# A change to a kernel

A Trainium2 kernel in Tile. Each change is traced through the code before it is run; then its result is given, and at the end why.

## The inputs

From the reference program:

~~~python
D_MODEL = 1024
BATCH = 1
SEQ = 1024
DEPTH = 1
GRID_W = 64
CTX_LEN = 256
NA_HEADS = 8
NA_DH = 64
NA_W = NA_HEADS * NA_DH
NA_KH = 8
NA_KW = 16
GDN_HEADS = 4
GDN_DK = 128
GDN_DV = 128
GDN_W = GDN_HEADS * GDN_DV
GDN_QKV_W = 2 * GDN_HEADS * GDN_DK + GDN_W
GDN_CHUNK = 64
CONV_K = 5
ROPE_AXIS_DIM = GDN_DK // 2
ROPE_BASE = 10000.0
EPS = 1e-6
MIX_W = NA_W + GDN_W
IN_WIDTHS = (NA_W, NA_W, NA_W, NA_W, GDN_QKV_W, GDN_W, 2 * GDN_HEADS, 2 * GDN_HEADS)
IN_DIM = sum(IN_WIDTHS)
IN_SPLITS = tuple(int(s) for s in np.cumsum(IN_WIDTHS)[:-1])
kernel_name = 'hybrid_natten_gdn_diffusion_block'
_drawn_inputs = setup_inputs
def setup_inputs(seed: int = 0) -> dict:
    key = jax.random.key(seed)
    ks = jax.random.split(key, 16)
    f32 = jnp.float32
    nrm = lambda kk, shape, s: jax.random.normal(kk, shape, f32) * s
    x = nrm(ks[0], (BATCH, SEQ, D_MODEL), 1.0)
    c = nrm(ks[1], (BATCH, D_MODEL), 1.0)
    ctx = nrm(ks[2], (BATCH, CTX_LEN, D_MODEL), 1.0)
    c_ctx = nrm(ks[3], (D_MODEL,), 1.0)
    w_ada = nrm(ks[4], (DEPTH, D_MODEL, 3 * D_MODEL), 0.5 * D_MODEL ** -0.5)
    b_ada = nrm(ks[5], (DEPTH, 3 * D_MODEL), 0.01)
    g_pre = 1.0 + nrm(ks[6], (DEPTH, D_MODEL), 0.02)
    g_post = 1.0 + nrm(ks[7], (DEPTH, D_MODEL), 0.02)
    w_in = nrm(ks[8], (DEPTH, D_MODEL, IN_DIM), D_MODEL ** -0.5)
    conv_w = nrm(ks[9], (DEPTH, CONV_K, GDN_QKV_W), CONV_K ** -0.5)
    rpb = nrm(ks[10], (DEPTH, NA_HEADS, 2 * NA_KH - 1, 2 * NA_KW - 1), 0.1)
    A_log = jnp.log(jax.random.uniform(ks[11], (DEPTH, 2, GDN_HEADS), f32, 1.0, 16.0))
    dt = jnp.exp(jax.random.uniform(ks[12], (DEPTH, 2, GDN_HEADS), f32,
                                    math.log(1e-3), math.log(1e-1)))
    dt_bias = dt + jnp.log(-jnp.expm1(-dt))
    gdn_norm_w = 1.0 + nrm(ks[13], (DEPTH, GDN_DV), 0.02)
    w_out = nrm(ks[14], (DEPTH, MIX_W, D_MODEL), MIX_W ** -0.5)
    return {'x': x, 'c': c, 'ctx': ctx, 'c_ctx': c_ctx, 'w_ada': w_ada, 'b_ada': b_ada,
            'g_pre': g_pre, 'g_post': g_post, 'w_in': w_in, 'conv_w': conv_w, 'rpb': rpb,
            'A_log': A_log, 'dt_bias': dt_bias, 'gdn_norm_w': gdn_norm_w, 'w_out': w_out}
def setup_inputs(seed=0):
    import zlib
    import numpy as np
    out = dict(_drawn_inputs(seed))
    spreads = {}
    factors = {'b_ada': 4.821, 'g_pre': 6.551, 'g_post': 8.0, 'rpb': 8.0, 'gdn_norm_w': 8.0}
    for name, (base, spread) in spreads.items():
        noise = np.random.default_rng([zlib.crc32(name.encode()), seed]).standard_normal(out[name].shape)
        drawn = base * np.exp(spread * noise) if base else spread * noise
        out[name] = jnp.asarray(drawn.astype(out[name].dtype))
    for name, factor in factors.items():
        out[name] = (out[name] * factor).astype(out[name].dtype)
    return out
~~~

## The kernel

This version passes the check below. Parts that the changes do not touch are left out, as marked.

~~~python
import math
from contextlib import ExitStack
import ml_dtypes
import numpy as np
import concourse.bass as bass
import concourse.tile as tile
from concourse import mybir
from concourse._compat import with_exitstack
F32 = mybir.dt.float32
F32R = mybir.dt.float32r
I32 = mybir.dt.int32
AF = mybir.ActivationFunctionType
ALU = mybir.AluOpType
AX = mybir.AxisListType
PSUM = bass.MemoryType.PSUM
DRAM = bass.MemoryType.DRAM
P = 128
D = 1024
S = 1024
CT = 256
KC = 8
EPS = 1e-6
NEG = -1.0e30
NCOLS = (24, 32, 32, 24)
KCOL0 = (0, 8, 24, 40)
GCOL0 = (8, 0, 0, 0)
CTYPE = (0, 1, 1, 2)
GW = 497
RPB_FRONT = 136
RPB_LEN = 136 + 3720 + 136
SKEW = RPB_LEN + 240
def host_consts():
# ... lines 33 to 36 left out
    masks = []
    a = np.arange(P) // 16
    c = np.arange(P) % 16
    for rt in range(2):
# ... lines 41 to 44 left out
        for ct in (0, 1, 3):
# ... lines 46 to 59 left out
    cr, sr, cc, sc = (f(z.astype(np.float64)).astype(np.float32)
                      for z, f in ((ar, np.cos), (ar, np.sin), (ac, np.cos), (ac, np.sin)))
# ... lines 62 to 65 left out
    return {
        "c128": np.ascontiguousarray(c128),
        "masks": np.concatenate(masks, axis=1).astype(ml_dtypes.bfloat16),
        "rope": np.ascontiguousarray(np.stack([rc, rs], axis=1)),
    }
MOFF = {}
# ... lines 72 to 76 left out
MTOT = _o
# ... lines 78 to 97 left out
def bc(ap, shape):
    return ap.to_broadcast(shape)
W_ORDER = [3, 0, 1, 2, 4, 5, 6, 7]
M_TAGS = {3: ("k", "v"), 7: ("kt", "kt")}
class K:
    def __init__(self, tc, I, out, dbg=None):
        self.tc, self.nc, self.I, self.out = tc, tc.nc, I, out
        self.dbg = dbg or {}
        self.gate = None
    def load(self, dst, src):
        r = self.nc.sync.dma_start(dst, src)
        self.last_load = r.ins.name
        if self.gate:
            self.tc.add_manual_dep(r.ins, self.gate, mybir.DependencyInfo(mybir.DependencyClass.NoSync,
                                   mybir.DependencyReason.DATA), reason="order of loads")
    def dump(self, name, ap):
        if name in self.dbg:
            self.nc.sync.dma_start(self.dbg[name], ap)
    def rsqrt(self, pool, x, n, tag):
        nc = self.nc
        y = pool.tile([P, n], F32, name=f"rq_y_{tag}", tag=f"rq_y{n}")
        t = pool.tile([P, n], F32, name=f"rq_t_{tag}", tag=f"rq_t{n}")
        nc.vector.tensor_scalar(t.bitcast(I32), x.bitcast(I32), 1, None, ALU.logical_shift_right)
        nc.vector.tensor_scalar(y.bitcast(I32), t.bitcast(I32), -1.0, float(0x5F3759DF), ALU.mult, ALU.add)
        for _ in range(3):
            nc.vector.tensor_tensor(t, y, y, ALU.mult)
            nc.vector.scalar_tensor_tensor(t, t, -0.5, x, ALU.mult, ALU.mult)
            nc.vector.scalar_tensor_tensor(y, t, 1.5, y, ALU.add, ALU.mult)
        return y
    def setup(self, ctx):
        tc, nc, I = self.tc, self.nc, self.I
        self.cp = ctx.enter_context(tc.tile_pool(name="cp", bufs=1, side="left"))
        self.dp = ctx.enter_context(tc.tile_pool(name="dp", bufs=1, space=DRAM))
        cp = self.cp
        c128 = cp.tile([P, 3 * P + 2], F32, name="c128")
# ... lines 133 to 137 left out
        self.cols = cp.tile([P, 117], F32, name="cols")
        self.gg_dram = self.dp.tile([1, D], F32, name="gg_dram")
        self.nwh = cp.tile([P, 1], F32, name="nwh")
        self.ones = cp.tile([P, 1], F32, name="ones")
        nc.gpsimd.memset(self.ones, 1.0)
    def phase0(self):
        tc, nc, I = self.tc, self.nc, self.I
        cp = self.cp
        self.hh = self.hp.tile([P, KC, S], F32R, name="hh")
        self.hl = self.hp.tile([P, KC, S], F32R, name="hl")
        self.chh = self.hp.tile([P, KC, CT], F32R, name="chh")
        self.chl = self.hp.tile([P, KC, CT], F32R, name="chl")
        np_, vp, ps = self.np, self.vp, self.ps
        self.v_dram = self.dp.tile([4, 64, 4, 512], F32, name="v_dram")
        self.gates = np_.tile([P, 10, 16], F32, name="gates")
        self.vcx = np_.tile([P, 2, 512], F32, name="vcx")
        with tc.tile_pool(name="p0", bufs=1, side="right", reuse_waits="tile") as p0:
            vt = p0.tile([P, P], F32, name="vt")
            nc.sync.dma_start(vt[:117], I["vecs"])
            pv = ps.tile([P, 512], F32, name="pv", tag="ta", bufs=3)
# ... lines 158 to 161 left out
            th = p0.tile([P, 16], F32, name="th")
            sc = self.sc = self.np.tile([P, 8, 32], F32, name="sc")
# ... lines 164 to 168 left out
            ss = p0.tile([P, 10], F32, name="ss")
            raw = p0.tile([P, KC, 512], F32, name="raw")
            xt = {}
            def load_x(t):
                x = p0.tile([P, D], F32, name=f"x{t}", tag="x", bufs=5)
                src = I["cx"][t * P:(t + 1) * P, :] if t < 2 else I["x"][(t - 2) * P:(t - 1) * P, :]
                self.load(x, src)
                sq = p0.tile([P, D], F32, name=f"sq{t}", tag="sq", bufs=1)
                nc.scalar.activation(sq, x, AF.Square, accum_out=ss[:, t:t + 1])
                xt[t] = x
            def norm_group(ts):
                n = len(ts)
                for t in ts:
                    if t not in xt:
                        load_x(t)
                var = p0.tile([P, 4], F32, name=f"var{ts[0]}", tag="var", bufs=2)
                nc.vector.tensor_scalar(var[:, :n], ss[:, ts[0]:ts[0] + n], 1.0 / D, EPS, ALU.mult, ALU.add)
                if n < 4:
                    nc.vector.memset(var[:, n:4], 1.0)
                r = self.rsqrt(p0, var, 4, f"x{ts[0]}")
                for i, t in enumerate(ts):
                    nc.vector.tensor_scalar(xt[t], xt[t], r[:, i:i + 1], None, ALU.mult)
            def turn(ts, k):
                pt = ps.tile([P, 512], F32, name=f"pt{ts[0]}_{k}", tag=("ta", "tb")[k % 2], bufs=3 - k % 2)
                for i, t in enumerate(ts):
                    nc.tensor.transpose(pt[:, i * P:(i + 1) * P], xt[t][:, k * P:(k + 1) * P], self.ident)
                return pt
            def modulate(src, hi, lo, k, w):
                m = hi.shape[-1]
                rw = raw[:, k, :m]
                nc.vector.tensor_scalar(rw, src, am[:, k, w:w + 1], ab[k // 4][:, 0, k % 4, w:w + 1],
                                        ALU.mult, ALU.add)
                nc.scalar.copy(hi, rw)
                eng = nc.gpsimd if k % 2 else nc.vector
                eng.tensor_tensor(lo, rw, hi.bitcast(F32), ALU.subtract)
# ... lines 204 to 207 left out
            am = p0.tile([P, 8, 2], F32, name="am")
            ab = []
            for hf in range(2):
                par = [ps.tile([P, 512], F32, name=f"par{hf}{n}", tag="pj", bufs=3) for n in range(2)]
                for k2 in range(4):
                    wt = p0.tile([P, 2, 2, 512], F32, name=f"wada{hf}{k2}", tag="wada", bufs=3)
# ... lines 214 to 224 left out
                rows = p0.tile([P, 2, 512], F32, name=f"rows{hf}", tag="rows", bufs=1)
                nc.vector.tensor_copy(rows[:, 0, :], par[0])
                nc.scalar.copy(rows[:, 1, :], par[1])
                pa = ps.tile([P, 512], F32, name=f"pa{hf}", tag="pj", bufs=3)[:, :16].rearrange(
# ... lines 229 to 232 left out
                abh = p0.tile([P, 2, 4, 2], F32, name=f"ab{hf}")
# ... lines 234 to 258 left out
        self.g_dram = self.dp.tile([P, SKEW], F32, name="g_dram")
        gd = self.g_dram[:, :]
# ... lines 261 to 263 left out
        self.gate = None
    def res_gate(self, cv, ps, q):
        nc, I = self.nc, self.I
        n = 256 * q
        st = lambda nm: self.wp.tile([P, 512], F32, name=nm, tag="st", bufs=4)
        acc = cv.tile([P, 256], F32, name=f"gacc{q}", tag="gacc", bufs=1)
# ... lines 270 to 284 left out
        pg = ps.tile([P, 512], F32, name=f"pg{q}", tag="ta", bufs=3)
# ... lines 286 to 289 left out
    def load_w(self, pool, c0, n, tag, bufs=(3, 4, 4), halves=2, load=None):
# ... lines 291 to 293 left out
        for kh in range(halves):
            wt = lambda c, dt, nb: pool.tile([P, 528], dt, name=f"w{c}_{tag}_{kh}", tag=f"w{c}", bufs=nb)[
# ... lines 296 to 309 left out
    def mm_chan(self, ps, w, hh, hl, t0, n, perm=False):
        nc = self.nc
        his, los = w
        for k in range(KC):
            wh, wl = his[k], los[k]
            xh, xl = hh[:, k, t0:t0 + n], hl[:, k, t0:t0 + n]
            if perm:
                xh, xl = (v.rearrange("p (a t c) -> p t a c", a=8, t=4) for v in (xh, xl))
            nc.tensor.matmul(ps, wh, xh, start=(k == 0), stop=False)
            nc.tensor.matmul(ps, wh, xl, start=False, stop=False)
            nc.tensor.matmul(ps, wl, xh, start=False, stop=(k == KC - 1))
    def mm_tok(self, ps, w, c0, n, xsel):
        nc = self.nc
        his, los = w
        for k in range(KC):
            wh, wl = his[k][:, c0:c0 + n], los[k][:, c0:c0 + n]
            xh, xl = xsel(k)
            nc.tensor.matmul(ps, xh, wh, start=(k == 0), stop=False)
            nc.tensor.matmul(ps, xl, wh, start=False, stop=False)
            nc.tensor.matmul(ps, xh, wl, start=False, stop=(k == KC - 1))
    def nat_tok(self, t):
        return lambda k: (self.hh[:, k, t * P:(t + 1) * P], self.hl[:, k, t * P:(t + 1) * P])
    def ctx_tok(self, t):
        return lambda k: (self.chh[:, k, t * P:(t + 1) * P], self.chl[:, k, t * P:(t + 1) * P])
    def values(self, pool, w, n, tiles):
        nc = self.nc
        m = 264 if n == 0 else 248
        for t in tiles:
            sel = self.nat_tok(t - 2) if t >= 2 else self.ctx_tok(t)
            pv = self.ps.tile([P, 512], F32, name=f"pv{t}_{n}", tag="pj", bufs=3)
            self.mm_tok(pv[:, :264], w, 0, 264, sel)
            if t >= 2:
                vt = self.wp.tile([P, 512], F32, name=f"vt{t}_{n}", tag="st", bufs=4)
                nc.scalar.copy(vt[:, :m], pv[:, :m])
                r = (t - 2) % 2 * 2
                nc.sync.dma_start(self.v_dram[(t - 2) // 2, :, r:r + 2, 264 * n:264 * n + m].rearrange("c r d -> r c d"),
                                  vt[:, :m])
            else:
                nc.scalar.copy(self.vcx[:, t, 264 * n:264 * n + m], pv[:, :m])
            if n:
                nc.vector.tensor_copy(self.gates[:, t, :], pv[:, 248:264])
    def na_proj(self, ap, ps):
        nc = self.nc
        def emit(nm, src, scale, c0):
            n = src.shape[-1]
            hi = self.wp.tile([P, 512], F32R, name=f"sh_{nm}", tag="st", bufs=4)[:, :n]
            lo = self.wp.tile([P, 512], F32R, name=f"sl_{nm}", tag="st", bufs=4)[:, :n]
            nc.scalar.activation(hi, src, AF.Copy, scale=scale)
            nc.vector.scalar_tensor_tensor(lo, src, scale, hi.bitcast(F32), ALU.mult, ALU.subtract)
            nc.sync.dma_start(self.qkh_dram[rows, c0:c0 + n], hi.bitcast(F32))
            nc.sync.dma_start(self.qkl_dram[rows, c0:c0 + n], lo.bitcast(F32))
        for p in range(4):
            rows = slice(P * p, P * p + P)
            w = self.load_w(self.wp, P * p, P, f"nq{p}")
            for gr in range(2):
                pq = ps.tile([P, 512], F32, name=f"pq{p}_{gr}", tag="pj", bufs=3)
# ... lines 366 to 370 left out
            for gr in (2, 0, 1):
                n = 512 if gr < 2 else 256
                pk = ps.tile([P, 512], F32, name=f"pk{p}_{gr}", tag="pj", bufs=3)
# ... lines 374 to 380 left out
    def gate_proj(self, ap, ps, j, c0):
        nc = self.nc
        w = self.load_w(self.wp, c0, P, f"gz{j}")
        for gr in range(2):
            pz = ps.tile([P, 512], F32, name=f"pz{j}_{gr}", tag="pj", bufs=3)
            self.mm_chan(pz, w, self.hh, self.hl, 512 * gr, 512)
            z = self.wp.tile([P, 512], F32, name=f"st_z{j}{gr}", tag="st", bufs=4)
            nc.scalar.activation(z, pz, AF.Tanh, scale=0.5)
            nc.vector.scalar_tensor_tensor(z, z, 1.0, pz, ALU.add, ALU.mult)
            nc.sync.dma_start(self.z_dram[P * j:P * j + P, 512 * gr:512 * gr + 512], z)
            yield
    def na_load(self, na, p):
        nc = self.nc
        if p % 2 == 0:
            na = self.pf
        qhd, qld = self.qkh_dram[:, :], self.qkl_dram[:, :]
        kl = na.tile([P, S + CT], F32, name=f"kl{p}", tag="kl")
        self.load(kl, qld[P * p:P * p + P, S:])
        qk = []
        for hh in range(2):
            r0 = P * p + 64 * hh
            H, L = (slice(0, 64), slice(64, 128)) if hh == 0 else (slice(64, 128), slice(0, 64))
            qs = na.tile([P, S], F32, name=f"qs{p}_{hh}", tag=f"qs{hh}")
            kh = na.tile([P, S + CT], F32, name=f"kh{p}_{hh}", tag=f"kh{hh}")
            self.load(qs[H], qhd[r0:r0 + 64, :S])
            self.load(qs[L], qld[r0:r0 + 64, :S])
            self.load(kh, bass.AP(qhd.tensor, qhd.offset + r0 * (2 * S + CT) + S,
                                          [[0, 2], [2 * S + CT, 64], [1, S + CT]]))
            qk.append(tuple(tuple(v.bitcast(F32R) for v in pr) for pr in ((qs, kh), (qs[H], kl[H]))))
        return qk
    def na_attn(self, na, ps):
        nc = self.nc
        mk = na.tile([P, MTOT], mybir.dt.bfloat16, name="mk")
        self.load(mk, self.I["masks"])
        gd = self.g_dram[:, :]
        vd = self.v_dram.rearrange("n c r d -> (c r) n d")
        def load(p):
            qk = self.na_qk.pop(p) if p in self.na_qk else self.na_load(na, p)
            gts = []
            for hh in range(2):
                gt = na.tile([P, GW], F32, name=f"gt{p}_{hh}", tag="gt", bufs=3)
                base = RPB_FRONT + (2 * p + hh) * 465 + 3 * 31 + 7
                self.load(gt, bass.AP(gd.tensor, gd.offset + base, [[SKEW, P], [1, GW]]))
                gts.append(gt)
            vv = na.tile([P, 4, 4, P], F32, name=f"vv{p}", tag="vv", bufs=2)
            for ct in range(4):
                c0, n = 4 * KCOL0[ct], 4 * NCOLS[ct]
                self.load(vv[:n, ct], vd[c0:c0 + n, :, P * p:P * p + P])
            zs = na.tile([P, S], F32, name=f"zs{p}", tag="zs", bufs=1)
            self.load(zs, self.z_dram[P * p:P * p + P, :])
            return qk, gts, vv, zs
        nxt = load(0)
        for p in range(4):
            qk, gts, vv, zs = nxt
            for rt in range(2):
                sums = na.tile([P, 4, 2, 2], F32, name=f"sums{p}_{rt}", tag="sums", bufs=2)
                po = ps.tile([P, 4, P], F32, name=f"po{p}_{rt}", tag="po", bufs=1)
                for ct in range(4):
                    self.na_unit(na, ps, p, rt, ct, qk, vv, gts, mk, sums, po)
                    if p < 3 and (rt, ct) == (0, 1):
                        self.gate = self.scan_loads if p == 0 else None
                        nxt = load(p + 1)
                        self.gate = None
                    yield
                zv = zs[:, 512 * rt:512 * rt + 512].rearrange("p (a t c) -> p a t c", a=8, t=4)
                nc.vector.tensor_tensor(zv, po.rearrange("p t (a c) -> p a t c", a=8), zv, ALU.mult)
                rs = na.tile([P, 8], F32, name=f"rs{p}_{rt}", tag="rs", bufs=2)
                nc.vector.tensor_tensor(rs.rearrange("p (a b) -> p a b", a=4), sums[:, :, :, 0], sums[:, :, :, 1],
                                        ALU.add)
                nc.vector.tensor_scalar(rs, rs, 2.0, None, ALU.mult)
                nc.vector.reciprocal(rs, rs)
                rb = na.tile([P, 8, 64], F32, name=f"rb{p}_{rt}", tag="rb", bufs=1)
                nc.gpsimd.tensor_copy(rb, bc(rs.unsqueeze(2), [P, 8, 64]))
                pt = ps.tile([P, 512], F32, name=f"prt{p}_{rt}", tag="sl", bufs=2)
                for ct in range(4):
                    nc.tensor.transpose(pt[:, ct * P:(ct + 1) * P],
                                        rb[:, 2 * ct:2 * ct + 2, :].rearrange("p a b -> p (a b)"), self.ident)
                nc.vector.tensor_tensor(zv, pt.rearrange("p (t a c) -> p a t c", t=4, a=8), zv, ALU.mult)
            if p < 3:
                self.load(self.m_dram[P * p:P * p + P, :], zs)
            else:
                self.split_m(3, zs)
            if p == 2:
                self.w_out_early(self.pf, [("kl", 10), ("qs0", 8), ("qs1", 8), ("kh0", 10), ("kh1", 10)])
                self.w_out_early(self.g3, [("o", 8)])
    def w_out_early(self, pool, tags):
        for tag, n in tags:
            w = pool.tile([P, n, P], F32, name=f"wo_{tag}{len(self.wos)}", tag=tag, bufs=1 if pool is self.pf else 2).rearrange(
                "p t c -> p (t c)")
            for o in range(0, n * P - D + 1, D):
                self.wos.append(w[:, o:o + D])
                if len(self.wos) % 2 == 0:
                    self.split_w(W_ORDER[len(self.wos) // 2 - 1], *self.wos[-2:])
    def split_w(self, k, hi, lo):
        nc = self.nc
        hr, lr = hi.bitcast(F32R), lo.bitcast(F32R)
        for o in range(0, D, 512):
            raw = self.g3.tile([P, 512], F32, name=f"wor{k}_{o}", tag="wor", bufs=2)
            nc.sync.dma_start(raw, self.I["w_out"][k * P:(k + 1) * P, o:o + 512])
            nc.scalar.copy(hr[:, o:o + 512], raw)
            nc.gpsimd.tensor_tensor(lr[:, o:o + 512], raw, hi[:, o:o + 512], ALU.subtract)
        self.wo[k] = (hr, lr)
    def split_m(self, k, z):
        nc = self.nc
        hi, lo = (self.g3.tile([P, 10, P], F32, name=f"m{c}{k}", tag=tag, bufs=2).rearrange("p t c -> p (t c)")[
            :, :D] for c, tag in zip("hl", M_TAGS[k]))
        nc.scalar.copy(hi.bitcast(F32R), z)
        nc.vector.tensor_tensor(lo.bitcast(F32R), z, hi, ALU.subtract)
        self.ms[k] = (hi.bitcast(F32R), lo.bitcast(F32R))
    def na_unit(self, na, ps, p, rt, ct, qk, vv, gts, mk, sums, po):
        nc = self.nc
        u = 4 * rt + ct
        nco = NCOLS[ct]
        n, m = 12 * nco, 4 * nco
        mo = MOFF[(rt, CTYPE[ct])]
        tls, tcs = [], []
        for hh in range(2):
            gt = gts[hh]
            gv = bass.AP(gt.tensor, gt[:, (4 * (1 - rt)) * 31 + GCOL0[ct]:].offset,
                         [list(gt.ap[0]), [4 * 31, 3], [1, nco], [31, 4]])
            gm = na.tile([P, 384], F32, name=f"gm{p}_{u}_{hh}", tag="gm", bufs=2)
            nc.gpsimd.tensor_tensor(gm[:, :n].rearrange("p (n c r) -> p n c r", c=nco, r=4), gv,
                                    mk[:, mo:mo + n].rearrange("p (n c r) -> p n c r", c=nco, r=4), ALU.add)
            pcb = ps.tile([P, 512], F32, name=f"pc{p}_{u}_{hh}", tag="sc", bufs=2)
            pl = ps.tile([P, 512], F32, name=f"pl{p}_{u}_{hh}", tag="sl", bufs=2)
            pc = pcb[:, :256]
            pl3 = pl[:, :n].rearrange("p (n c r) -> p n c r", c=nco, r=4)
            for i, (a, b) in enumerate(qk[hh]):
                nc.tensor.matmul(pc, a[:, u * P:(u + 1) * P], b[:, S:S + CT], start=(i == 0), stop=(i == 1))
            for i, (a, b) in enumerate(qk[hh]):
                bv = b[:, 256 * rt:256 * rt + 768].rearrange("p (n r c) -> p n c r", c=64, r=4)[
                    :, :, KCOL0[ct]:KCOL0[ct] + nco, :]
                nc.tensor.matmul(pl3, a[:, u * P:(u + 1) * P], bv, start=(i == 0), stop=(i == 1))
            mi = na.tile([P, 1], F32, name=f"mi{p}_{u}_{hh}", tag="mi", bufs=4)
            nm = na.tile([P, 1], F32, name=f"nm{p}_{u}_{hh}", tag="nm", bufs=4)
            pt = na.tile([P, 640], F32, name=f"pt{p}_{u}_{hh}", tag="pt", bufs=3)
            nc.vector.tensor_reduce(mi, pc, AX.X, ALU.max, negate=True)
            nc.vector.tensor_tensor_reduce(pt[:, :n], pl[:, :n], gm[:, :n], -1.0, mi, ALU.add, ALU.min, nm)
            nc.scalar.activation(pt[:, :n], pt[:, :n], AF.Exp, bias=nm, scale=-1.0, accum_out=sums[:, ct, hh, 0:1])
            nc.scalar.activation(pt[:, 384:640], pc, AF.Exp, bias=nm, accum_out=sums[:, ct, hh, 1:2])
            for rc in range(3):
                nc.tensor.transpose(pl[:m, rc * P:(rc + 1) * P], pt[:, rc * m:(rc + 1) * m], self.ident)
            tl = na.tile([P, 384], F32, name=f"tl{p}_{u}_{hh}", tag="tl", bufs=4)
            nc.vector.tensor_copy(tl[:m, :], pl[:m, :384])
            tls.append(tl)
            for cc in range(2):
                nc.tensor.transpose(pc[:, cc * P:(cc + 1) * P], pt[:, 384 + cc * P:384 + (cc + 1) * P], self.ident)
            tcx = na.tile([P, 2, P], F32, name=f"tcx{p}_{u}_{hh}", tag="tcx", bufs=4)
            nc.scalar.copy(tcx.rearrange("p c q -> p (c q)"), pc)
            tcs.append(tcx)
        for rc in range(3):
            for hh in range(2):
                hb = 64 * hh
                nc.tensor.matmul(po[hb:hb + 64, ct, :], vv[:m, ct, rt + rc, hb:hb + 64], tls[hh][:m, rc * P:(rc + 1) * P],
                                 start=(rc == 0), stop=False, tile_position=(0, hb))
        for cc in range(2):
            for hh in range(2):
                hb = 64 * hh
                nc.tensor.matmul(po[hb:hb + 64, ct, :], self.vcx[:, cc, P * p + hb:P * p + hb + 64], tcs[hh][:, cc, :],
                                 start=False, stop=(cc == 1), tile_position=(0, hb))
    def phase2(self):
        tc, nc, I = self.tc, self.nc, self.I
        ps = self.ps
        with tc.tile_pool(name="cv", bufs=1, side="right", reuse_waits="tile") as cv:
            rope = cv.tile([P, 2, 8, 64], F32, name="rope")
            nc.sync.dma_start(rope, I["rope"])
            done = None
            for h in range(4):
# ... lines 549 to 557 left out
                for t0 in (0, 2, 6):
                    n = 2 if t0 == 0 else 4
                    pt = ps.tile([P, 4, P], F32, name=f"vtp{h}_{t0}", tag="tb", bufs=2)
# ... lines 561 to 563 left out
                    vs = cv.tile([P, 4, P], F32, name=f"vs{h}_{t0}", tag="tok", bufs=3)
# ... lines 565 to 571 left out
    def conv(self, cv, ps, chunk, tag, has_ctx):
        nc = self.nc
        w = self.load_w(self.wp, 2048 + P * chunk, P, f"g{tag}")
        xp = cv.tile([P, 1286], F32, name=f"xp_{tag}", tag="xp", bufs=2)
        acc = cv.tile([P, 1282], F32, name=f"acc_{tag}", tag="acc", bufs=5)
# ... lines 577 to 581 left out
        if has_ctx:
            pc = ps.tile([P, 512], F32, name=f"gpc_{tag}", tag="pj", bufs=3)
            self.mm_chan(pc[:, :CT], w, self.chh, self.chl, 0, CT)
            nc.scalar.copy(xp[:, 2:258], pc[:, :CT])
        for gr in range(2):
            pl = ps.tile([P, 512], F32, name=f"gpl_{tag}{gr}", tag="pj", bufs=3)
# ... lines 588 to 598 left out
    def col(t):
        return t * P if t < 2 else t * P + 2
    def qk_tok(self, cv, ps, h, qa, ka, rope):
        nc, col = self.nc, self.col
        kq = cv.tile([P, 18, P], F32, name=f"kq{h}", tag="kq", bufs=2)
        for which, acc in ((1, qa), (0, ka)):
            groups = ((2, 4), (6, 4)) if which else ((0, 2), (2, 4), (6, 4))
            first, m = groups[0][0], 10 - 2 * which
            ss = cv.tile([P, m], F32, name=f"ss{h}{which}", tag=f"ss{which}", bufs=2)
            pts = []
            for t0, n in groups:
                pt = ps.tile([P, 4, P], F32, name=f"tp{h}_{which}_{t0}", tag="ta", bufs=3)
                for t in range(t0, t0 + n):
                    nc.tensor.transpose(pt[:, t - t0, :], acc[:, col(t):col(t) + P], self.ident)
                for t in range(n):
                    sq = cv.tile([P, P], F32, name=f"sq{h}_{which}{t0 + t}", tag="sq", bufs=1)
# ... lines 615 to 621 left out
            for (t0, n), pt in zip(groups, pts):
                tok = cv.tile([P, 4, P], F32, name=f"tok{h}_{which}_{t0}", tag="tok", bufs=3)
                nc.vector.tensor_tensor(tok[:, :n, :], pt[:, :n, :],
                                        bc(r[:, t0 - first:t0 - first + n].unsqueeze(2), [P, n, P]), ALU.mult)
                if t0:
                    rot = cv.tile([P, 4, P], F32, name=f"rot{h}_{which}{t0}", tag="sr", bufs=2)
# ... lines 628 to 636 left out
                pb = ps.tile([P, 4, P], F32, name=f"tb{h}_{which}_{t0}", tag="tb", bufs=2)
# ... lines 638 to 645 left out
    def gate_prep(self, vp, ps):
        tc, nc, I = self.tc, self.nc, self.I
        gt = self.gates
        T = lambda nm, pool=vp: pool.tile([P, 4, 2, 10], F32, name=nm)
        cp = self.cp
        gv = lambda lo: gt[:, :, lo:lo + 8].rearrange("p t (d h) -> p h d t", d=2)
        sm = vp.tile([P, 2, 4, 2], F32, name="sm")
# ... lines 653 to 677 left out
        ea = vp.tile([P, 4, 2], F32, name="ea")
        nc.scalar.activation(ea, sm[:, 0], AF.Exp)
        nc.vector.scalar_tensor_tensor(v8(g), v8(y), -1.0, b8(ea), ALU.mult, ALU.mult)
        pg = ps.tile([P, 512], F32, name="pgc", tag="ta", bufs=3)
# ... lines 682 to 694 left out
        pgt = ps.tile([P, 512], F32, name="pgt", tag="ta", bufs=3)
        nc.tensor.transpose(pgt[:80, :P], fl(gc), self.ident)
        gct = vp.tile([80, P], F32, name="gct")
        nc.vector.tensor_copy(gct, pgt[:80, :P])
        self.gc_dram = self.dp.tile([80, P], F32, name="gc_dram")
        nc.sync.dma_start(self.gc_dram, gct)
    def delta_front(self, g3, ps, h, kq):
        nc = self.nc
        gcd = self.gc_dram[:, :]
        for t0 in range(0, 10, 2):
            em = g3.tile([P, 2, 2, P], F32, name=f"em{h}_{t0}", tag="em", bufs=2)
            nc.sync.dma_start(em, bass.AP(gcd.tensor, gcd.offset + (20 * h + t0) * P, [[0, P], [10 * P, 2], [1, 2 * P]]))
            if t0:
                eq = g3.tile([P, 2, 2, P], F32, name=f"eq{h}_{t0}", tag="eq", bufs=2)
# ... lines 709 to 716 left out
            pk = ps.tile([P, 2, 2, P], F32, name=f"pk{h}_{t0}", tag="ta", bufs=3)
# ... lines 718 to 723 left out
            pm = g3.tile([P, 2, 2, P], F32, name=f"pm{h}_{t0}", tag="pm", bufs=2)
            qe = g3.tile([P, 2, 2, P], F32, name=f"qe{h}_{t0}", tag="qe", bufs=2) if t0 else None
# ... lines 726 to 736 left out
    def inv_load(self, g3, h):
        nc = self.nc
        ab = g3.tile([80, 32, 32], F32, name=f"ab{h}", tag="ab", bufs=2)
        pd = self.pm_dram[h][:, :, :, :]
        for d in range(2):
            for b in range(4):
                r0 = 40 * d + 10 * b
                nc.sync.dma_start(ab[r0:r0 + 10], bass.AP(pd.tensor, pd.offset + 32 * b * 20 * P + d * 10 * P + 32 * b,
                                                          [[P, 10], [20 * P, 32], [1, 32]]))
        return ab
    def inv_blocks(self, g3, hs, abs_):
# ... lines 748 to 750 left out
        for h in hs:
            vb = g3.tile([80, 32, 32], F32, name=f"vb{h}", tag="vb", bufs=2)
# ... lines 753 to 756 left out
            tbs.append(g3.tile([80, 256], F32, name=f"tb{h}", tag="tb", bufs=2))
# ... lines 758 to 769 left out
        for h, vb in zip(hs, vbs):
            yd = self.dp.tile([80, 32, 32], F32, name=f"yd{h}")
# ... lines 772 to 774 left out
    def inv_merge(self, g3, ps, h, yd):
        nc = self.nc
        pm = g3.tile([P, 2, 10, P], F32, name=f"pmf{h}", tag="pm", bufs=1)
        nc.sync.dma_start(pm, self.pm_dram[h])
        vd = g3.tile([P, 2, 10, 32], F32, name=f"vd{h}", tag="vd", bufs=1)
        ld = g3.tile([P, 2, 10, 32], F32, name=f"ld{h}", tag="ld", bufs=1)
# ... lines 781 to 784 left out
        tm = g3.tile([P, 2, 10, P], F32, name=f"tm{h}", tag="tm", bufs=1)
        xo = g3.tile([P, 10, 64], F32, name=f"xo{h}", tag="xo", bufs=1)
# ... lines 787 to 796 left out
        zt = g3.tile([P, 2, 10, 32], F32, name=f"zt{h}", tag="zt", bufs=1)
        for d in range(2):
            pz = ps.tile([P, 10, 32], F32, name=f"tz{h}_{d}", tag="ta", bufs=3)
# ... lines 800 to 808 left out
        for d in range(2):
            for b in (0, 2):
                s1, s2 = slice(32 * b, 32 * b + 32), slice(32 * b + 32, 32 * b + 64)
                up = d == 0 or b == 2
                lo = d == 1 or b == 0
                if up:
                    pu = ps.tile([P, 10, 32], F32, name=f"tu{h}_{d}{b}", tag="tb", bufs=2)
                    for t in range(10):
                        nc.tensor.matmul(pu[s1, t, :], zt[s2, d, t, :], vd[s2, d, t, :], start=True, stop=True,
                                         tile_position=(32 * b + 32, 32 * b))
                    dst = tm[s1, 0, :, s2] if d == 0 else xo[s1, :, 32:64]
                    nc.vector.tensor_scalar(dst, pu[s1], -1.0, None, ALU.mult)
                if lo:
                    pl = ps.tile([P, 10, 32], F32, name=f"tl{h}_{d}{b}", tag="tb", bufs=2)
                    for t in range(10):
                        nc.tensor.matmul(pl[s2, t, :], vd[s2, d, t, :], zt[s2, d, t, :], start=True, stop=True,
                                         tile_position=(32 * b + 32, 32 * b + 32))
                    dst = tm[s2, 1, :, s1] if d == 1 else xo[s2, :, 0:32]
                    nc.vector.tensor_scalar(dst, pl[s2], -1.0, None, ALU.mult)
        yield
        z2 = g3.tile([P, 2, 10, 64], F32, name=f"z2{h}", tag="z2", bufs=1)
        A, B = slice(0, 64), slice(64, 128)
        parts = [(d, t0, 5) for t0 in (0, 5) for d in range(2)]
        for d, t0, n in parts:
            pz = ps.tile([P, 8, 64], F32, name=f"tz2{h}_{d}{t0}", tag="ta", bufs=3)
            for t in range(n):
                lo = xo[A, t0 + t, :] if d == 0 else tm[A, 1, t0 + t, A]
                nc.tensor.matmul(pz[B, t, :], pm[A, d, t0 + t, B], lo, start=True, stop=True, tile_position=(0, 64))
            nc.scalar.copy(z2[B, d, t0:t0 + n], pz[B, :n])
        yield
        for d, t0, n in parts:
            pu = ps.tile([P, 8, 64], F32, name=f"tu2{h}_{d}{t0}", tag="tb", bufs=2)
            for t in range(n):
                if d == 0:
                    nc.tensor.matmul(pu[A, t, :], z2[B, d, t0 + t, :], tm[B, 0, t0 + t, B], start=True, stop=True,
                                     tile_position=(64, 0))
                else:
                    nc.tensor.matmul(pu[B, t, :], xo[B, t0 + t, :], z2[B, d, t0 + t, :], start=True, stop=True,
                                     tile_position=(64, 64))
            if d == 0:
                nc.vector.tensor_scalar(tm[A, 0, t0:t0 + n, B], pu[A, :n], -1.0, None, ALU.mult)
            else:
                nc.vector.tensor_scalar(tm[B, 1, t0:t0 + n, A], pu[B, :n], -1.0, None, ALU.mult)
        yield
        nc.sync.dma_start(self.tm_dram[h], tm)
    def delta_scan(self, g3, ps, h):
        nc = self.nc
        tl = lambda nm, n, b: g3.tile([P, n, P], F32, name=f"{nm}{h}", tag=nm, bufs=b)
        k, v, kt_, tm, qe, eq = tl("k", 10, 2), tl("v", 10, 2), tl("kt", 10, 2), tl("tm", 20, 2), tl("qe", 16, 1), tl("eq", 16, 1)
        if h == 0:
            for c in "hl":
                self.wos.append(g3.tile([P, D], F32, name=f"w{c}7"))
        if h == 2:
            self.split_w(W_ORDER[0], *self.wos)
        for dst, src in ((k, self.k_dram[h]), (v, self.vt_dram[h]), (tm, self.tm_dram[h]), (kt_, self.kt_dram[h]),
                         (qe, self.qe_dram[h]), (eq, self.eq_dram[h])):
            r = nc.sync.dma_start(dst, src)
        if h == 0:
            self.scan_loads = r.ins.name
        if h == 3:
            self.w_out_early(g3, [("tm", 20)])
        tm, qe, eq = (w.rearrange("p (d t) c -> p d t c", d=2) for w in (tm, qe, eq))
        o = g3.tile([P, 8, P], F32, name=f"o{h}", tag="o", bufs=2)
        order = [list(range(10)), [1, 0] + list(range(9, 1, -1))]
        seen = set()
        st = [None, None]
        chain = [ps.tile([P, 512], F32, name=f"pa{h}_{d}", tag=f"pa{d}", bufs=1)[:, :P] for d in range(2)]
        for i in range(10):
            for d in range(2):
# ... lines 878 to 880 left out
                if i < 9:
                    kd = g3.tile([P, P], F32, name=f"kd{nm}", tag="kdt", bufs=3)
                    nc.scalar.activation(kd, kt_[:, t, :], AF.Copy, scale=self.kd[:, h, d, t:t + 1])
                if d == 1:
                    vb = g3.tile([P, P], F32, name=f"vb{nm}", tag="vbt", bufs=2)
# ... lines 886 to 888 left out
                if i:
                    y = g3.tile([P, P], F32, name=f"y{nm}", tag="yt", bufs=3)
# ... lines 891 to 894 left out
                vn = g3.tile([P, P], F32, name=f"vn{nm}", tag="vnt", bufs=4)
                nc.tensor.matmul(pa, tm[:, d, t, :], y, start=True, stop=True)
                if d == 0:
                    nc.scalar.activation(vn, pa, AF.Copy, scale=self.beta[:, h, 0, t:t + 1])
                else:
                    nc.scalar.copy(vn, pa)
                if i < 9:
                    nc.tensor.matmul(pa, kd, vn, start=True, stop=True)
                    sn = g3.tile([P, P], F32, name=f"s{nm}", tag=f"st{d}", bufs=3)
# ... lines 904 to 908 left out
                if t >= 2:
                    po = ps.tile([P, 4, P], F32, name=f"po{nm}", tag="os", bufs=1)
                    nc.tensor.matmul(po[:, 0, :], eq[:, d, t - 2, :], st[d], start=True, stop=False)
                    nc.tensor.matmul(po[:, 0, :], qe[:, d, t - 2, :], vn, start=False, stop=True)
                    ot = o[:, t - 2, :]
                    if t not in seen:
                        nc.scalar.copy(ot, po[:, 0, :])
                        seen.add(t)
                    else:
                        nc.vector.tensor_tensor(ot, po[:, 0, :], ot, ALU.add)
                if i < 9:
                    st[d] = sn
            yield
        self.dump(f"o{h}", o)
        zg = g3.tile([P, S], F32, name=f"zg{h}", tag="zg", bufs=1)
        nc.sync.dma_start(zg, self.z_dram[512 + P * h:512 + P * h + P, :])
        sq = g3.tile([P, P], F32, name=f"osq{h}", tag="osq", bufs=1)
        var = g3.tile([P, 8], F32, name=f"ovar{h}", tag="ovar", bufs=2)
# ... lines 927 to 931 left out
        for gr in range(2):
            pt = ps.tile([P, 4, P], F32, name=f"ot{h}_{gr}", tag="os", bufs=1)
            for t in range(4):
                nc.tensor.transpose(pt[:, t, :], o[:, 4 * gr + t, :], self.ident)
            z = zg[:, 512 * gr:512 * gr + 512]
            nc.vector.scalar_tensor_tensor(z, pt.rearrange("p t c -> p (t c)"), self.nwh, z, ALU.mult, ALU.mult)
        if h < 3:
            nc.sync.dma_start(self.m_dram[512 + h * P:512 + (h + 1) * P, :], zg)
        else:
            self.split_m(7, zg)
        yield
    def phase4(self, p4, ps, last):
        nc, I = self.nc, self.I
        g3 = self.g3
        tl = lambda c, k: p4.tile([P, D], F32, name=f"{c}{k}")
        gt = lambda tag, n: g3.tile([P, n, P], F32, name=f"fin{tag}", tag=tag, bufs=2).rearrange("p t c -> p (t c)")
        tm = gt("tm", 20)
        late = dict(zip(W_ORDER[5:], ((tm[:, :D], tm[:, D:2 * D]), (gt("k", 10)[:, :D], gt("v", 10)[:, :D]),
                                      (tl("wh", 7), tl("wl", 7)))))
        for k in W_ORDER:
            if k not in self.ms and k != 7:
                raw = p4.tile([P, D], F32, name=f"mr{k}", tag="raw", bufs=3)
# ... lines 954 to 960 left out
        ggb = p4.tile([P, D], F32, name="ggb")
        gd = self.gg_dram[:, :]
        nc.sync.dma_start(ggb, bass.AP(gd.tensor, gd.offset, [[0, P], [1, D]]))
        banks = {"sc": 2, "sl": 2, "po": 1, "pa0": 1, "pa1": 1, "os": 1}
        tags = [tag for tag, n in banks.items() for _ in range(n)]
        xs = []
        def products(py, t, n, ks):
            tt, nn = slice(t * P, (t + 1) * P), slice(512 * n, 512 * n + 512)
            for k in ks:
                (mh, ml), (wh, wl) = self.ms[k], self.wo[k]
                nc.tensor.matmul(py, mh[:, tt], wh[:, nn], start=(k == W_ORDER[0]), stop=False)
                nc.tensor.matmul(py, ml[:, tt], wh[:, nn], start=False, stop=False)
                nc.tensor.matmul(py, mh[:, tt], wl[:, nn], start=False, stop=(k == W_ORDER[-1]))
        for tg in range(0, 8, 4):
            tns = [(t, n) for t in range(tg, tg + 4) for n in range(2)]
            pys = {}
            new = lambda tn, tag: pys.update({tn: ps.tile([P, 512], F32, name=f"py{tn[0]}_{tn[1]}", tag=tag,
                                                          bufs=banks[tag])})
            rest = W_ORDER
            if tg == 0:
                for tn, tag in zip(tns[:7], tags):
                    new(tn, tag)
                for i, k in enumerate(W_ORDER[:6]):
                    if i == 3:
                        for _ in last:
# ... lines 986 to 989 left out
                rest = W_ORDER[6:]
                xs = [g3.tile([P, 16, P], F32, name=f"fin{c}", tag=c, bufs=1).rearrange("p t c -> p (t c)")
                      for c in ("qe", "eq")]
            else:
                for tn, tag in zip(tns, tags):
                    new(tn, tag)
            for tn in tns:
                products(pys[tn], *tn, W_ORDER if tn == (3, 1) else rest)
                t, n = tn
                if n:
                    self.out_tile(p4, t, [pys[t, n] for n in range(2)], ggb,
                                  *(x[:, D * (t % 2):D * (t % 2) + D] for x in xs))
    def out_tile(self, p4, t, py, ggb, x, y):
        nc, I = self.nc, self.I
        nc.sync.dma_start(x, I["x"][t * P:(t + 1) * P, :])
        ss = p4.tile([P, 2], F32, name=f"yss{t}", tag="yss", bufs=2)
        for n in range(2):
            nc.scalar.activation(y[:, 512 * n:512 * n + 512], py[n], AF.Square, accum_out=ss[:, n:n + 1])
        var = p4.tile([P, 1], F32, name=f"yv{t}", tag="yv", bufs=2)
        nc.vector.tensor_tensor(var, ss[:, 0:1], ss[:, 1:2], ALU.add)
        nc.vector.tensor_scalar(var, var, 1.0 / D, EPS, ALU.mult, ALU.add)
        r = self.rsqrt(p4, var, 1, f"y{t}")
        for n in range(2):
            nn = slice(512 * n, 512 * n + 512)
            nc.vector.scalar_tensor_tensor(y[:, nn], py[n], r, ggb[:, nn], ALU.mult, ALU.mult)
        nc.gpsimd.tensor_tensor(y, y, x, ALU.add)
        nc.sync.dma_start(self.out[t * P:(t + 1) * P, :], y)
    def phase_a2(self):
        tc, ps = self.tc, self.ps
        with tc.tile_pool(name="a2", bufs=1, side="right", reuse_waits="tile") as ap:
            def projections():
                for h in (2, 3):
                    yield from self.gate_proj(ap, ps, 4 + h, 3584 + P * h)
                pr = self.na_proj(ap, ps)
                for _ in range(5):
                    yield next(pr)
                w = self.load_w(self.wp, [(1024, 264)], 264, "nv0", halves=4)
                for t in range(2, 12, 2):
                    self.values(ap, w, 0, [t % 10, t % 10 + 1])
                    yield
                self.na_qk = {0: self.na_load(self.pf, 0)}
                yield from pr
            yds = {}
            def blocks():
                for hs in ((0, 1), (2, 3)):
                    abs_ = [self.inv_load(ap, h) for h in hs]
                    yield
                    ys = yield from self.inv_blocks(ap, hs, abs_)
                    yds.update(zip(hs, ys))
                    yield
            def merges():
                for h in range(4):
                    while h not in yds:
                        yield
                    yield from self.inv_merge(ap, ps, h, yds[h])
                    yield
# ... lines 1046 to 1049 left out
            for _ in pr:
                for i, (g, r) in enumerate(zip(gens, (3, 3))):
                    credit[i] += r
                    while credit[i] > 0:
# ... lines 1054 to 1058 left out
    def phase_b(self):
        tc = self.tc
        g3 = self.g3
        self.wos, self.wo, self.ms = [], {}, {}
        def scans(ps):
            for h in range(4):
                yield from self.delta_scan(g3, ps, h)
        with tc.tile_pool(name="bs", bufs=1, space=PSUM, reuse_waits="tile") as ps:
            sc = scans(ps)
            done = 0
            with tc.tile_pool(name="na", bufs=1, side="right", reuse_waits="tile") as na:
                for u, _ in enumerate(self.na_attn(na, ps)):
                    while done < min(43, (u + 1) * 1.38):
                        next(sc)
                        done += 1
            with tc.tile_pool(name="p4", bufs=1, side="right", reuse_waits="tile") as p4:
                self.phase4(p4, ps, sc)
    def run(self):
        tc = self.tc
        with ExitStack() as ctx:
            self.setup(ctx)
            dt = lambda nm, shape: self.dp.tile(shape, F32, name=nm)
# ... lines 1081 to 1087 left out
            self.qkh_dram, self.qkl_dram = (self.dp.tile([512, S + S + CT], F32, name=f"qk{c}_dram") for c in "hl")
            self.z_dram = dt("z_dram", [D, S])
            self.m_dram = dt("m_dram", [D, S])
            with tc.tile_pool(name="np", bufs=1, side="right", reuse_waits="tile") as self.np, ExitStack() as fx:
                with tc.tile_pool(name="wp", bufs=1, side="left", reuse_waits="tile") as self.wp, \
                     tc.tile_pool(name="hp", bufs=1, side="left", reuse_waits="tile") as self.hp, \
                     tc.tile_pool(name="as", bufs=1, space=PSUM, reuse_waits="tile") as self.ps:
                    with tc.tile_pool(name="vp", bufs=1, side="right", reuse_waits="tile") as self.vp:
                        self.phase0()
                    self.phase2()
                    self.pf = fx.enter_context(tc.tile_pool(name="pf", bufs=1, side="right", reuse_waits="tile"))
                    self.phase_a2()
                with tc.tile_pool(name="g3", bufs=1, side="left", reuse_waits="tile") as self.g3:
                    self.phase_b()
@with_exitstack
def hybrid_kernel(ctx, tc, I, out, dbg=None):
    K(tc, I, out, dbg).run()
def kernel(**inputs):
    import concourse.bacc as bacc
    from concourse.bass_utils import run_bass_kernel_spmd
    nc = bacc.Bacc("TRN2", target_bir_lowering=False, num_devices=1)
    arrays = layout_inputs(inputs)
    I = {k: nc.dram_tensor(f"in_{k}", v.shape, mybir.dt.from_np(v.dtype), kind="ExternalInput").ap()
         for k, v in arrays.items()}
    out = nc.dram_tensor("out_y", (S, D), F32, kind="ExternalOutput").ap()
    with tile.TileContext(nc, schedule_with_timeline_sim=True) as tc:
        hybrid_kernel(tc, I, out)
    r = run_bass_kernel_spmd(nc, [{f"in_{k}": v for k, v in arrays.items()}], core_ids=[0])
    return r.results[0]["out_y"].reshape(1, S, D)
~~~

## The check

Each version is built for the chip and then run in the instruction-level simulator with its race detector on. The run must end, and the outputs must be finite and agree with the reference within bounds. A version can fail by a data race, a semaphore race, a deadlock, NaN or inf, wrong values, a read of memory that it has not written, or a refusal by the build. The simulator fills memory that was never written with NaN and refuses most reads of bytes that still belong to an earlier tile. Tile gives a tile its slot at its first write; tiles of one tag take their slots in the order in which the code first writes them, while other ready work may be reordered; a deadlock over slots is found when the kernel is built.

## Change 1, to the kernel above

~~~diff
--- before.py
+++ after.py
@@ -103,6 +103,7 @@
     def __init__(self, tc, I, out, dbg=None):
         self.tc, self.nc, self.I, self.out = tc, tc.nc, I, out
         self.dbg = dbg or {}
+        self.na_first = None
         self.gate = None
     def load(self, dst, src):
         r = self.nc.sync.dma_start(dst, src)
@@ -410,8 +411,6 @@
         return qk
     def na_attn(self, na, ps):
         nc = self.nc
-        mk = na.tile([P, MTOT], mybir.dt.bfloat16, name="mk")
-        self.load(mk, self.I["masks"])
         gd = self.g_dram[:, :]
         vd = self.v_dram.rearrange("n c r d -> (c r) n d")
         def load(p):
@@ -426,6 +425,7 @@
             for ct in range(4):
                 c0, n = 4 * KCOL0[ct], 4 * NCOLS[ct]
                 self.load(vv[:n, ct], vd[c0:c0 + n, :, P * p:P * p + P])
+            self.na_first = self.na_first or self.last_load
             zs = na.tile([P, S], F32, name=f"zs{p}", tag="zs", bufs=1)
             self.load(zs, self.z_dram[P * p:P * p + P, :])
             return qk, gts, vv, zs
@@ -436,7 +436,7 @@
                 sums = na.tile([P, 4, 2, 2], F32, name=f"sums{p}_{rt}", tag="sums", bufs=2)
                 po = ps.tile([P, 4, P], F32, name=f"po{p}_{rt}", tag="po", bufs=1)
                 for ct in range(4):
-                    self.na_unit(na, ps, p, rt, ct, qk, vv, gts, mk, sums, po)
+                    self.na_unit(na, ps, p, rt, ct, qk, vv, gts, self.mk, sums, po)
                     if p < 3 and (rt, ct) == (0, 1):
                         self.gate = self.scan_loads if p == 0 else None
                         nxt = load(p + 1)
@@ -860,11 +860,14 @@
                 self.wos.append(g3.tile([P, D], F32, name=f"w{c}7"))
         if h == 2:
             self.split_w(W_ORDER[0], *self.wos)
-        for dst, src in ((k, self.k_dram[h]), (v, self.vt_dram[h]), (tm, self.tm_dram[h]), (kt_, self.kt_dram[h]),
-                         (qe, self.qe_dram[h]), (eq, self.eq_dram[h])):
-            r = nc.sync.dma_start(dst, src)
+        for i, (dst, src) in enumerate(((k, self.k_dram[h]), (v, self.vt_dram[h]), (tm, self.tm_dram[h]),
+                                        (kt_, self.kt_dram[h]), (qe, self.qe_dram[h]), (eq, self.eq_dram[h]))):
+            if h or i >= 3:
+                self.gate = self.na_first
+            self.load(dst, src)
+        self.gate = None
         if h == 0:
-            self.scan_loads = r.ins.name
+            self.scan_loads = self.last_load
         if h == 3:
             self.w_out_early(g3, [("tm", 20)])
         tm, qe, eq = (w.rearrange("p (d t) c -> p d t c", d=2) for w in (tm, qe, eq))
@@ -958,7 +961,7 @@
                 self.ms[k] = (mh, ml)
             if k not in self.wo:
                 self.split_w(k, *late[k])
-        ggb = p4.tile([P, D], F32, name="ggb")
+        ggb = g3.tile([P, D], F32, name="ggb", tag="zg", bufs=1)
         gd = self.gg_dram[:, :]
         nc.sync.dma_start(ggb, bass.AP(gd.tensor, gd.offset, [[0, P], [1, D]]))
         banks = {"sc": 2, "sl": 2, "po": 1, "pa0": 1, "pa1": 1, "os": 1}
@@ -1027,6 +1030,8 @@
                 for t in range(2, 12, 2):
                     self.values(ap, w, 0, [t % 10, t % 10 + 1])
                     yield
+                self.mk = self.pf.tile([P, MTOT], mybir.dt.bfloat16, name="mk")
+                self.load(self.mk, self.I["masks"])
                 self.na_qk = {0: self.na_load(self.pf, 0)}
                 yield from pr
             yds = {}
~~~

### Trace

1. The diff, hunk by hunk.
 - `__init__`: adds `self.na_first = None`.
 - `na_attn`, top: removes the `mk` tile from pool `na` and its load.
 - `na_attn.load`: after the `vv` loads, records `self.na_first` once, from `last_load`.
 - `na_attn` loop: `na_unit` receives `self.mk`.
 - `delta_scan`: the six loads go through `self.load`, gated on `na_first` for h of 1 or more, or i of 3 or more; `scan_loads` becomes `last_load`.
 - `phase4`: `ggb` leaves pool `p4` (own tag) for pool `g3`, tag `zg`, bufs=1, shape [P, D] F32.
 - `phase_a2`: `self.mk` is allocated in `pf` and loaded before `na_load(self.pf, 0)`.

2. `self.mk`: who writes it before the first read? `self.load(self.mk, self.I["masks"])` runs inside `projections`, just before `self.na_qk = {0: ...}`. That generator is drained by `for _ in pr` in `phase_a2`, if the left-out lines bind `pr` to it, as the name and the later use of `na_qk` suggest. The first read is in `na_unit`, `mk[:, mo:mo + n]`, on GpSimd in `phase_b`. The tile is tracked, so the read waits on the DMA. Does another tile of `pf` take its slot? In `pf`, `w_out_early` uses tags `kl`, `qs0`, `qs1`, `kh0` and `kh1` only. `pf` is opened on `fx` before `phase_a2` and closes after `phase_b`. Lifetime is sound.

3. Space. The masks are 12 x (24 + 32 + 24) = 960 columns per rt if the left-out `MOFF` lines follow `n = 12 * nco`, so 1920 bf16, 3840 B per partition. During `na` this only moves from `na` to `pf`. During `p4` it adds 3840 B while `ggb` frees 4096 B there. During `phase_a2` it adds 3840 B, and the total there cannot be formed, since `load_w`, `inv_blocks` and `phase_a2` are partly left out. No finding.

4. The gate. When `delta_scan` h=0 is first entered, is `na_first` set? `na_attn` runs `nxt = load(0)` before its first yield, and `next(sc)` happens only in the body of the loop over those yields. So it is set, to the name of the `vv` load for ct=3. For h=0 the first three loads see `self.gate`, which `phase0` left at None, and loads 3 to 5 carry the edge. Each edge points at an already emitted load that depends on phase 2 data, not on the scan, so it makes no cycle.

5. The reverse gate. `load(1)` uses `self.gate = self.scan_loads` at (rt, ct) = (0, 1), which is reached after the body for u=0. There `done < min(43, 1.38)` makes two calls, so h=0 has emitted its loads and `self.scan_loads = self.last_load` is set to the `eq` load. `delta_scan` resets `self.gate = None` before any yield, so no gate leaks across generators. The edges run from na `load(0)` to scan loads to na `load(1)`, which has no loop.

6. `ggb` on tag `zg`. The other tiles of that tag are `zg{h}` from `delta_scan`: `zg = g3.tile([P, S], F32, name=f"zg{h}", tag="zg", bufs=1)`, first written by `nc.sync.dma_start(zg, self.z_dram[...])`. Sizes agree at 4096 B. With one slot, the order of first writes decides. Is `zg3` written before or after `ggb`?

7. Count the yields. One `yield` stands inside `for i in range(10)`, and one at the end after `split_m(7, zg)` or the store, so each h gives 11 and four give 44. `zg{h}` is created between the 10th and the 11th yield of its h. For h=3 these are yields 43 and 44.

8. Count the calls in `phase_b`. `na_attn` yields 4 x 2 x 4 = 32 times.
 - u=0: bound 1.38, done becomes 2.
 - u=15: bound 22.08, done becomes 23.
 - u=30: bound 42.78, done becomes 43.
 - u=31: bound min(43, 44.16) = 43, no further call.

 So 43 calls are made and the generator stops at the yield after i=9 of h=3. `zg3` has not been written yet. The constant 43 fits 44 minus one, so the left-out scan lines need not hold another yield.

9. Continue into `phase4(p4, ps, sc)`. Its order is the loop over `W_ORDER`, then `ggb = g3.tile(..., tag="zg", bufs=1)` with `nc.sync.dma_start(ggb, ...)`, then the group tg=0. There, at `if i == 3:`, comes `for _ in last:`, which makes the 44th call and emits the `zg3` load, its gating and `self.split_m(7, zg)`. The first-write order on tag `zg` is therefore zg0, zg1, zg2, ggb, zg3.

10. Can `ggb` take the slot? `zg2` is last read by its store to `m_dram`, which depends on nothing later. So `ggb` gets the slot once that store is done.

11. When does `ggb` release it? Its readers are in `out_tile`: `nc.vector.scalar_tensor_tensor(y[:, nn], py[n], r, ggb[:, nn], ALU.mult, ALU.mult)`, for t=0 to 7. The first of these reads `py` of t=0, which needs every product of that bank. `rest = W_ORDER[6:]` is (6, 7), and `products` takes `(mh, ml), (wh, wl) = self.ms[k], self.wo[k]`. For k=7, `self.ms[7]` is written by `split_m(7, zg)` from `zg3`, through `nc.scalar.copy(hi.bitcast(F32R), z)` and a subtract.

12. Close the loop: `zg3`'s first write waits for the release of `ggb`. That release waits for every `out_tile`, each of which waits for the matmuls with `ms[7]`. Those wait for `split_m(7, zg3)`, which waits for `zg3`'s first write. Could reordering break this? Ready work may move, but tiles of one tag are first written in code order, and `ggb`'s DMA precedes `zg3`'s in the code. Could a second slot help? `bufs=1` on both calls. The cycle holds on every schedule. In the kernel before the change `ggb` had its own tag in `p4`, so `zg3` waited only on `zg2`.

13. Remaining places. `w_out_early`, `split_w` and the `fin` tiles keep their tags. The moved `scan_loads` name still comes from the `eq` load. DMA into `ggb` and the VectorE read of it use SBUF, which both may access.

14. Weighing: the space in `phase_a2` is unresolved but small, and the mask and gate changes order correctly. The slot cycle between `ggb` and `zg3` is certain and is met while slots are being allocated, so the build should report a deadlock before any simulation.

Verdict before the run: it deadlocks (chance of passing: 3 in 100).

### Result

The version deadlocked.

~~~text
DeadlockException: Deadlock detected!
Tile zg3_9680 (needed by I-9681, InstDMACopy from kernel.py::927) is waiting for a slot of tag 'zg' of pool 'g3' (bufs=1); all of that tag's slots are held by ggb_9608.
Tile ot3_1_9713 (needed by I-9714, InstMatmult from kernel.py::938) is waiting for a slot of tag 'os' of pool 'bs' (bufs=1); all of that tag's slots are held by ot3_0_9707.
Tile py4_0_9951 (needed by I-9959, InstMatmult from kernel.py::974) is waiting for a slot of tag 'sc' of pool 'bs' (bufs=2); all of that tag's slots are held by py0_0_9610, py0_1_9611.
Tile py5_0_9953 (needed by I-10031, InstMatmult from kernel.py::974) is waiting for a slot of tag 'sl' of pool 'bs' (bufs=2); all of that tag's slots are held by py1_0_9612, py1_1_9613.
Tile py6_0_9955 (needed by I-10103, InstMatmult from kernel.py::974) is waiting for a slot of tag 'po' of pool 'bs' (bufs=1); all of that tag's slots are held by py2_0_9614.
Tile py6_1_9956 (needed by I-10127, InstMatmult from kernel.py::974) is waiting for a slot of tag 'pa0' of pool 'bs' (bufs=1); all of that tag's slots are held by py2_1_9615.
Tile py7_0_9957 (needed by I-10175, InstMatmult from kernel.py::974) is waiting for a slot of tag 'pa1' of pool 'bs' (bufs=1); all of that tag's slots are held by py3_0_9616.
If the tiles on a line above must be live at the same time, raise bufs= for their tag or give some of them another tag.
  line 1118, in kernel: with tile.TileContext(nc, schedule_with_timeline_sim=True) as tc:
~~~

## Trying a fix

Step 12 of the trace found this cycle: zg3_9680, needed by I-9681 at line 927, waits for the only slot of tag 'zg' (bufs=1), held by ggb_9608. The repair must first write ggb after zg3, while keeping it on that slot.

~~~diff
--- before.py
+++ after.py
@@ -962,7 +962,4 @@
             if k not in self.wo:
                 self.split_w(k, *late[k])
-        ggb = g3.tile([P, D], F32, name="ggb", tag="zg", bufs=1)
-        gd = self.gg_dram[:, :]
-        nc.sync.dma_start(ggb, bass.AP(gd.tensor, gd.offset, [[0, P], [1, D]]))
         banks = {"sc": 2, "sl": 2, "po": 1, "pa0": 1, "pa1": 1, "os": 1}
         tags = [tag for tag, n in banks.items() for _ in range(n)]
@@ -991,4 +988,7 @@
                         products(pys[tn], *tn, [k])
                 new(tns[7], "os")
+                ggb = g3.tile([P, D], F32, name="ggb", tag="zg", bufs=1)
+                gd = self.gg_dram[:, :]
+                nc.sync.dma_start(ggb, bass.AP(gd.tensor, gd.offset, [[0, P], [1, D]]))
                 rest = W_ORDER[6:]
                 xs = [g3.tile([P, 16, P], F32, name=f"fin{c}", tag=c, bufs=1).rearrange("p t c -> p (t c)")
~~~

The order on tag zg becomes zg0 to zg3, then ggb. The slot's release by zg3 needs only split_m(7, zg), not out_tile, so the cycle is gone; ggb still precedes the first out_tile. No byte is added. The left-out lines after "for _ in last:" likely only drain the generator. The remaining risk is a second fault hidden behind the deadlock, in the moved masks or the gates, and it looks small. Chance of passing: 88 in 100.

The patched version passed the check.

The patch cures the fault for the check: the build orders all instructions, and the run ends with good values. It was not run on a chip. The cause's "must first write ggb after zg3, while keeping it on that slot" holds only if the shared slot is kept; a separate slot would also break the cycle. The load of `ggb` now waits for the last use of `zg3`. That the left-out lines after `for _ in last:` only drain the generator was a guess.

## Why change 1 failed

The deciding rule comes from the check's text: tiles of one tag are first written in the order in which the code writes them. On a one-slot tag, a tile must therefore be releasable without anything that a later tile of the tag supplies. Before the change `ggb` had its own slot in `p4`, so its place ahead of `for _ in last:` did no harm.

On a chip. The build stops while the instructions are being ordered, so no program exists and nothing reaches a chip.

The trace in hindsight. The forecast was right. Steps 8, 9, 11 and 12 decided it: 43 calls, the late `zg3`, and the closed loop, which the message confirms. The recounted bounds 1.38, 22.08 and 42.78 hold; 3840 B and 44 yields agree with the printed lines but also rest on lines left out.

Step 4 is false where it says the gate load "depends on phase 2 data": that `vv` load for p=0 reads columns 0 to 127 of `v_dram`, written by `self.values(ap, w, 0, ...)` in `phase_a2`. Its conclusion, no cycle from the gate, stands.

Step 2 guessed how the left-out lines bind `pr`. Steps 7 and 8 assumed no yield in left-out scan lines, and step 3's `MOFF` was inferred. The patched version keeps `mk` in `pf` and the load gates, and it passed, so it settles the doubts about `pr`, the space and the gates. The message bears out the write order of steps 7 to 9. The figure of 3840 B stays inferred.

To carry over. When a tile is moved onto a one-slot tag that a generator also uses, count how far the generator has run at that line, and check whether any use of the new tile needs a tile of that tag which is first written later.
